# A change to a kernel

A Trainium2 kernel in raw Bass. Each change is traced through the code before it is run; then its result is given, and at the end why.

## The inputs

From the reference program:

~~~python
D_MODEL = 1024
BATCH = 1
SEQ = 128
DEPTH = 2
DEC_BATCH = 1
DEC_SEQ = 512
PAST_LEN = 128
GRID_W = 64
EPS = 1e-6
ROPE_THETA = 10000.0
QBLOCK = 128
NEG_INF = -1e30
NA_HEADS = 6
NA_DH = 64
NA_WIN_R = 8
NA_WIN_C = 16
NA_QB = NA_WIN_C
NA_KB = 2 * NA_WIN_C
NA_WIDTH = NA_HEADS * NA_DH
POOL_WINDOWS = (2, 4, 8, 16)
POOL_G = 64
POOL_WIDTH = POOL_G * len(POOL_WINDOWS)
MLA_HEADS = 6
MLA_NOPE = 64
MLA_ROPE = 32
MLA_QK = MLA_NOPE + MLA_ROPE
MLA_V = 64
MLA_Q_RANK = 256
MLA_KV_RANK = 128
MLA_WIDTH = MLA_HEADS * MLA_V
MIX_WIDTH = NA_WIDTH + POOL_WIDTH + MLA_WIDTH
IN_SPLITS = (NA_WIDTH, NA_WIDTH, NA_WIDTH, POOL_WIDTH, MLA_Q_RANK, MLA_KV_RANK, MLA_ROPE)
IN_WIDTH = sum(IN_SPLITS)
PEER_HEADS = 8
PEER_NKEYS = 128
PEER_NEXP = PEER_NKEYS * PEER_NKEYS
PEER_DKEY = 128
PEER_TOPK = 16
PEER_TOK_BLOCK = 128
kernel_name = 'hybrid_flow_backbone_step'
~~~

The reference program's inputs, by name, type and shape:

~~~text
x_prompt: float32 [1, 128, 1024]
x_sample: float32 [1, 512, 1024]
c: float32 [1, 1024]
cache_nat_k: float32 [1, 2, 128, 6, 64]
cache_nat_v: float32 [1, 2, 128, 6, 64]
cache_mla_ckv: float32 [1, 2, 128, 128]
cache_mla_krope: float32 [1, 2, 128, 32]
c_ctx: float32 [1024]
w_mod: float32 [2, 1024, 6144]
b_mod: float32 [2, 6144]
norm1: float32 [2, 1024]
norm2: float32 [2, 1024]
w_in: float32 [2, 1024, 1824]
na_q_norm: float32 [2, 64]
na_k_norm: float32 [2, 64]
na_rel_bias: float32 [2, 6, 15, 31]
pool_w: float32 [2, 4, 64, 64]
pool_scale: float32 [2, 256]
mla_cq_norm: float32 [2, 256]
mla_ckv_norm: float32 [2, 128]
mla_w_uq: float32 [2, 256, 6, 96]
mla_w_ukv: float32 [2, 128, 6, 128]
mla_q_norm: float32 [2, 96]
mla_k_norm: float32 [2, 96]
w_out: float32 [2, 1024, 1024]
peer_wq: float32 [2, 1024, 1024]
peer_subkeys: float32 [2, 2, 128, 64]
peer_u: float32 [2, 16384, 1024]
peer_v: float32 [2, 16384, 1024]
~~~

## The kernel

This version passes the check below. Parts that the changes do not touch are left out, as marked.

~~~python
import itertools
import numpy as np
import concourse.bass as bass
from concourse import mybir
from contextlib import ExitStack
P = 128
D = 1024
KC = D // P
LAYERS = 2
NB = 5
CTX = NB
NKB = NB + 1
GRID_W, ROWS, STRIP = 64, 8, 16
EPS = 1e-6
HEADS = 6
DH = 64
WIDTH = HEADS * DH
WIN_R, WIN_C = 8, 16
POOLS = (2, 4, 8, 16)
POOL_G = 64
POOL_W = POOL_G * len(POOLS)
QK, ROPE, KVR, QR = 96, 32, 128, 256
PH, NKEYS, TOPK = 8, 128, 16
# ... lines 24 to 26 left out
RB = (2 * WIN_R - 1) * (2 * WIN_C - 1)
RB_PAD = 64
RUN = (ROWS - 1) * (2 * WIN_C - 1) + SPAN
BIAS = 272
V_BMOD, V_N1, V_N2, V_CQ, V_CTX, V_C, V_END = 0, 48, 56, 64, 66, 74, 82
V_NQ, V_NK = 82, 83
G_NQ, G_NK, G_MQ, G_MK, G_CKV, G_POOL, G_END = 0, 64, 128, 224, 320, 448, 704
CHUNK = {f"m{i}": ("mod", 512 * i, 512) for i in range(12)}
CHUNK.update(A=("in", 0, WIDTH), B=("in", WIDTH, WIDTH), C=("in", 2 * WIDTH, WIDTH),
             D=("in", 3 * WIDTH, POOL_W + QR), E=("in", 3 * WIDTH + POOL_W + QR, KVR + ROPE),
             P0=("pool", 0, 0), P1=("pool", 1, 0), o0=("out", 0, 512), o1=("out", 512, 512),
             q0=("q", 0, 512), q1=("q", 512, 512))
SLOTS = 2
HEAD_SLOTS = ((0, "C", 0), (0, "o1", 0))
MOD_TILES = 4
GROUP = ((0,), (1, 2, 3, 4))
TAILS = ((0,), (1,), (2,), (3, 4))
# ... lines 44 to 46 left out
U_RING, V_RING, DIAGS = 4, 4, 7
# ... lines 48 to 74 left out
class Steps:
    def __init__(self, sem, steps):
        self.sem, self.no = sem, {step: i + 1 for i, step in enumerate(steps)}
    def at(self, step):
        return self.no[step]
    def done(self, step):
        return self.sem, self.no[step]
class Slots:
# ... lines 83 to 90 left out
    def fills(self, key):
        return self.full[self.slot(key)]
    def filled(self, key):
        return self.fills(key), self.no[key] // self.n + 1
class Banks:
    def __init__(self, full, free):
        self.full, self.free, self.n = full, free, len(full)
        self.at, self.turn, self.prior = {}, {}, {}
# ... lines 99 to 107 left out
        self.at[key], self.turn[key] = best, self.count[lead]
        self.prior[key] = [p for p in dict.fromkeys(self.latest[i] for i in best) if p is not None]
# ... lines 110 to 115 left out
    def fills(self, key):
        return self.full[self.lead(key)]
    def frees(self, key):
        return self.free[self.lead(key)]
    def filled(self, key):
        return self.full[self.lead(key)], self.turn[key]
    def freed(self, key):
        return self.free[self.lead(key)], self.turn[key]
def chunk_of(step):
    kind = step[0]
# ... lines 126 to 139 left out
    kind = step[0]
# ... lines 141 to 148 left out
def modulation(l, first, last):
    out = []
    for m in range(first, last):
        out += [("mrow", l, m)]
        out += [("mcol", l, m)] * (m not in (4, 5, 10, 11))
    return out
# ... lines 155 to 167 left out
def heads_of(l, blocks):
    n, last = len(blocks), blocks[-1] == GROUP[1][-1]
    keys = blocks + (CTX,) * last
    products = [(ch, l, b) for ch in "AB" for b in blocks]
    slots = []
    for i in range(len(products) + 2):
        slots += [[("tu", *k) for k in products[i - 2:i - 1] if i >= 2] + [("sc", *k) for k in products[i - 1:i] if i]
                  + [("pr", *k) for k in products[i:i + 1]]]
    out = [s for slot in slots[:-2] for s in slot] + [("ct", l)] * last
    ends = slots[-2:]
    later = [("pp", l, b) for b in GROUP[1] if last and pooled_later(l, b)]
    for i in range(n + len(keys) + 2):
        j = i - n
        out += [("us", l, b) for b in blocks[i - 2:i - 1] if i >= 2]
        out += [("ks", l, b) for b in keys[j - 2:j - 1] if j >= 2]
        out += [("cq", l, b) for b in blocks[i - 1:i] if i]
        out += [("ck", l, b) for b in keys[j - 1:j] if j >= 1]
        out += ends.pop(0) if ends else []
        out += [("pr", "D", l, b) for b in blocks[i:i + 1]]
        out += later[j:j + 1] if j >= 0 else []
        out += [("pr", "E", l, b) for b in blocks[j:j + 1] if j >= 0]
        out += [("up", l, b) for b in blocks[i - 1:i] if i]
        out += [("kp", l, b) for b in keys[j - 1:j] if j >= 1]
        out += [("sc", "D", l, b) for b in blocks[i:i + 1]]
        out += [("sc", "E", l, b) for b in blocks[j:j + 1] if j >= 0]
        out += [("pr", "C", l, b) for b in blocks[j - 2:j - 1] if j >= 2]
        out += [("uT", l, b) for b in blocks[i - 2:i - 1] if i >= 2]
        out += [("kT", l, b) for b in keys[j - 2:j - 1] if j >= 2]
        out += [("kv", l, b) for b in keys[j - 1:j] if j >= 1]
    return out
def pooling_of(l, grp):
    return [s for g in range(2) for s in [("pd", l, grp, g)] + [("py", l, g, b) for b in GROUP[grp]]]
def attention(l, items):
    out = []
    for i in range(len(items) + 2):
        if i < len(items):
            out += [("s", l, *items[i])]
        if 1 <= i <= len(items):
            out += [("pt", l, *items[i - 1])]
        if i >= 2:
            out += [("pv", l, *items[i - 2])]
    return out
def items_of(kind, blocks):
    return [(kind, b, h) for b in blocks for h in range(HEADS)]
def tail(l, t):
    blocks, out = TAILS[t], []
    n = len(blocks)
    out += [("ot", l, blocks[0])]
    for i in range(n + 1):
        if i < n:
            out += [("o", l, blocks[i], 0), ("o", l, blocks[i], 1)]
        if i:
            out += [("nT", "n2", l, blocks[i - 1])]
        if i < n:
            out += [("nx", "n2", l, blocks[i])]
        if i + 1 < n:
            out += [("ot", l, blocks[i + 1])]
    out += [("q", l, t, h) for h in range(PH)]
    return out
def blend(main, other):
    out, j = [], 0
    for i, step in enumerate(main):
        out += [step]
# ... lines 231 to 237 stand in the diff
        out += [("row", r)]
        past = r - V_LAG - 2
# ... lines 240 to 242 left out
def weave(first, end, mixer):
    total = sum(cost(s) for s in mixer)
    out, i, done, n = [], 0, 0.0, end - first
    for step in row_steps(first, end):
        out += [step]
        if step[0] != "row" or step[1] % TOPK == TOPK - 1:
            continue
        share = total * (step[1] - first + 1) / n
        while i < len(mixer) and done + cost(mixer[i]) / 2 <= share:
            done += cost(mixer[i])
            out += [mixer[i]]
            i += 1
# ... lines 255 to 263 stand in the diff
def sample_back(l):
    return attention(l, items_of("na", TAILS[3])) + tail(l, 3)
# ... lines 266 to 268 left out
def whole_order():
    square, turn = norm1(0, GROUP[0])
    end = tail(0, 0)
    heads = heads_of_prompt(0)
    first, second = heads[:heads.index(("sc", "E", 0, 0))], heads[heads.index(("sc", "E", 0, 0)):]
    attended = attention(0, items_of("na", GROUP[0]) + items_of("mla", GROUP[0]))
    cut = attended.index(("s", 0, "mla", 0, 0))
    plan = [("w0", 0), ("lv", 0), ("w0", 1), ("lxp",), ("w0", 2), ("w0", 3), ("vec", 0)]
    plan += modulation(0, 0, 2) + [("lg", 0), ("k0",), square] + modulation(0, 2, 4) + [("lx",), ("lgb", 0, 0), turn] + first
# ... lines 278 to 288 stand in the diff
    plan += weave(664, 640 + 94, modulation(1, 10, 12) + norm1(1, (3, 4)) + heads_of(1, (3, 4))
                  + first_sample_block(1))
    plan += weave(734, 858, sample_middle(1))
    plan += weave(858, 980, sample_back(1))
    plan += row_steps(980, ALL_ROWS + V_LAG + 2)
    return plan
def fills_of(step):
    kind = step[0]
    if kind == "vec":
# ... lines 298 to 305 stand in the diff
        return [(step[1:], 1, step if step[1] == "C" else ("sc", *step[1:]))]
    if kind == "tu":
        return [((step[1] + "t", *step[2:]), 1, step)]
    if kind == "ct":
# ... lines 310 to 320 left out
    if kind in ("uT", "kT"):
# ... lines 322 to 349 left out
def gain_at_turn(ch, b):
    return ch == "A" or ch == "B" and b > 0
def build(nc, x_prompt, x_sample, c, c_ctx, cache_nat_k, cache_nat_v, cache_mla_ckv, cache_mla_krope,
# ... lines 353 to 357 left out
    with ExitStack() as ctx:
        def sb(name, free, dt=f32, parts=P):
            return ctx.enter_context(nc.sbuf_tensor(name, [parts, free], dt))
        sems = {}
        def sem(name):
            if name not in sems:
                sems[name] = ctx.enter_context(nc.semaphore(name))
            return sems[name]
# ... lines 366 to 368 left out
        HO = sb("h_or_mixed", NB * D)
        NA = sb("na_qkv", 5376)
        ML = sb("mla_qkv_or_x_and_queries", 8832)
        RI = sb("expert_rows", (U_RING + V_RING) * D)
        PQ = sb("first_queries", PH * P)
# ... lines 374 to 386 stand in the diff
        ckvc = sb("cached_ckv", KVR)
        krope = sb("rope_keys", NKB * ROPE)
        sk_raw = sb("subkeys", P)
        ident = sb("ident", P)
# ... lines 391 to 398 stand in the diff
        stp = sb("stat_biased", 4 * 8)
# ... lines 400 to 413 left out
        def xb(b):
            if b < 2:
                return HO[:, 0:D] if b else XP[:, :]
            at = (0, 3840, 4864)[b - 2]
# ... lines 418 to 421 left out
        def pq_of(b):
            lo = (1024, 5888, 6912)[max(b - 2, 0)]
            at = PQ[:, :] if b < 2 else ML[:, lo:lo + D]
# ... lines 425 to 428 left out
        def chunk_view(no, n=512):
            s = slot_of[no]
            at = (RI if s >= SLOTS else WR)[:, s % SLOTS * KC * 512:(s % SLOTS + 1) * KC * 512]
# ... lines 432 to 452 left out
        def xn1(l, b):
            i = b % 2
            return u_ring[1 + i] if b and l == 0 else SC[:, D * i:D * (i + 1)]
        xn2 = SC[:, D:2 * D]
        pool_in = SC[:, 0:4 * POOL_W].rearrange("p (b n) -> p b n", b=4)
        sq = SC[:, 1024:1600]
        qnb = [SC[:, 1600 + 576 * i:1600 + 576 * (i + 1)] for i in range(3)]
        turned = SC[:, 3328:3520].rearrange("p (h e) -> p h e", h=HEADS)
        lat_T = SC[:, 3520:3776].rearrange("p (k t) -> p k t", k=2)
# ... lines 462 to 468 stand in the diff
            return (prob if item[0] or item[2] else head_prob)[item_no[item] % 2]
        def turned_probs(item):
            return (prob_T if item[0] or item[2] else head_prob_T)[item_no[item] % 2]
# ... lines 472 to 483 stand in the diff
        ropes = GB[:, 1920:1920 + 256].rearrange("p (b s n) -> p b s n", b=4, s=2)
        bias = GB[:, 0:HEADS * BIAS].rearrange("p (h n) -> p h n", h=HEADS)
# ... lines 486 to 490 left out
        plan = whole_order()
        when = {step: i for i, step in enumerate(plan)}
        assert len(when) == len(plan)
        def of_kind(*kinds):
            return [s for s in plan if s[0] in kinds]
        banks = Banks(family("bank_full", 4), family("bank_free", 4))
        for i, step in enumerate(plan):
            for key, n, until in fills_of(step):
                banks.place(key, n, i, when[until])
        def bank(key):
            return work[:, banks.lead(key), :]
# ... lines 502 to 507 left out
        for step in plan:
# ... lines 509 to 521 left out
        for key in qn_turns:
# ... lines 523 to 532 left out
        def prior(turns, key, n=1):
# ... lines 534 to 554 left out
        chunks, chunk_end = [], {}
        for step in plan:
            ch = chunk_of(step)
            if ch and ch not in chunk_end:
                chunks += [ch]
            if ch:
                chunk_end[ch] = step
        chunk_no = {ch: i for i, ch in enumerate(chunks)}
        last_in = [len(chunks)] * SLOTS + [chunk_no[ch] for ch in HEAD_SLOTS]
        slot_of, turn_of, slot_before, latest = [], [], [], [None] * len(last_in)
        for no in range(len(chunks)):
            free = [i for i in range(len(last_in)) if no <= last_in[i]]
            best = min(free, key=lambda i: when[chunk_end[chunks[latest[i]]]] if latest[i] is not None else -1)
            slot_before += [chunk_end[chunks[latest[best]]] if latest[best] is not None else None]
            turn_of += [slot_of.count(best)]
            slot_of += [best]
# ... lines 571 to 578 stand in the diff
        gate_bias_in = family("gate_bias_in", 2)
        cached_in, cached_v_in, small_in, bias_in = (
            sem(n) for n in ("cached_in", "cached_v_in", "small_in", "bias_in"))
        weights_in = family("weights_in", SLOTS + len(HEAD_SLOTS))
# ... lines 583 to 592 stand in the diff
        tokens_scaled = Steps(sem("tokens_scaled"), [s[1:] for s in of_kind("nx")])
        keys_scaled = Steps(sem("keys_scaled"), of_kind("ks"))
        gained = Steps(sem("gain_applied"), [k for s in plan for k in (
            [s[1:]] if s[0] == "sc" and s[1] != "D" and not gain_at_turn(s[1], s[3]) else [("uq", *s[1:])] if s[0] == "us" else
            [("ukv", *s[1:])] if s[0] == "ks" else [])])
        roped = Steps(sem("roped"), [("uq" if s[0] == "us" else "ukv", *s[1:]) for s in of_kind("us", "ks")
                                     if 1 <= s[2] < NB])
        rope_step = sem("rope_step")
        pool_in_ready = Steps(sem("pool_in_ready"), [s[2:] if s[0] == "pr" else s[1:] for s in of_kind("pr", "pp")
                                                             if s[0] == "pp" or s[1] == "D" and not pooled_later(*s[2:])])
        rope_keys = Steps(sem("rope_keys_copied"), [s[2:] for s in of_kind("pr") if s[1] == "E"])
        values_ready = Steps(sem("mla_values_ready"), [s[1:] for s in of_kind("kp")])
        assembled = Steps(sem("keys_assembled"), [s[1:] for s in of_kind("kv")])
        biased_items = [s[1:] for s in items if s[2] == "na" and s[3] > 0]
        bias_added = Steps(sem("bias_added"), biased_items)
        mask_added = Steps(sem("mask_added"), biased_items)
        maxima = Steps(sem("maxima_ready"), [s[1:] for s in items])
        inv_ready = Steps(sem("inv_sums_ready"), rss.turns)
# ... lines 611 to 670 left out
        def _(sp):
            def weights(no):
                l, name, _ = chunks[no]
# ... lines 674 to 677 left out
                if matrix == "pool":
                    dst, src = chunk_view(no), t_pool[:, 8 * first:8 * first + 8, :]
                else:
                    dst = chunk_view(no, n)
                    src = arrays[matrix][l, :, first:first + n].rearrange("(k p) n -> p k n", p=P)
                sp.dma_start(dst, src).then_inc(chunk_in(chunks[no])[0], 16)
# ... lines 684 to 694 stand in the diff
                             peer_subkeys[l].rearrange("p m k -> m p k")).then_inc(subkeys_in, 16)
            def load_prompt():
                sp.dma_start(XP[:, :], x_prompt).then_inc(xp_in, 16)
            def load_gains(l):
                if l:
                    sp.wait_ge(mask_added.sem, mask_added.at([k for k in biased_items if k[0] == l - 1][-1]))
                    sp.wait_ge(*banks.filled(("pv", l - 1, "na", NB - 1)))
                for a, n, src in ((G_NQ, DH, na_q_norm), (G_NK, DH, na_k_norm), (G_MQ, QK, mla_q_norm),
                                  (G_MK, QK, mla_k_norm), (G_CKV, KVR, mla_ckv_norm), (G_POOL, POOL_W, pool_scale)):
                    sp.dma_start(gains[:, a:a + n], src[l].partition_broadcast(P)).then_inc(gains_in, 16)
# ... lines 705 to 709 left out
            def load_gate_bias(l, which):
                if l:
                    sp.wait_ge(*x_updated.done(("fin", NB - 1) if which else ("o", 0, NB - 1, 1)))
                at = (3 * which + 2) * D
# ... lines 714 to 743 left out
            def load_bias(l):
                sp.wait_ge(*banks.filled(("ukv", l, CTX)))
                sp.wait_ge(*roped.done(("ukv", l, NB - 1)))
                for h in range(HEADS):
                    src = bass.AP(tensor=rel_bias.tensor, offset=RB_PAD + (l * HEADS + h) * RB - STRIP,
# ... lines 749 to 776 left out
            for step in plan:
# ... lines 778 to 782 left out
            sp.wait_ge(k_out, 16 * LAYERS)
            sp.wait_ge(v_out, 16 * LAYERS)
            sp.wait_ge(latent_out, 32 * LAYERS)
            for i in range(4):
                sp.wait_ge(x_stored[i], 16)
# ... lines 788 to 795 stand in the diff
            g.affine_select(out=ident[:, :], in_=ident[:, :], compare_op=ALU.not_equal, fill=1.0,
                            base=0, pattern=[[-1, P]], channel_multiplier=1).then_inc(setup, 1)
            for l in range(LAYERS):
                g.memset(skT[l][:, :], 0.0).then_inc(setup, 1)
            g.iota(iota_i[:, :], [[1, 16]], base=0, channel_multiplier=0).then_inc(setup, 1)
            pool.wait_ge(setup, IOTA_I)
            g.tensor_copy(iota[:, :], iota_i[:, :]).then_inc(setup, 1)
            g.tensor_tensor(pick[:, :], ident[:, 0:2], ident[:, 32:34], ALU.add).then_inc(picker, 1)
            for q in (2, 3):
                pool.wait_ge(picker, q - 1)
                g.tensor_tensor(pick[:, :], pick[:, :], ident[:, 32 * q:32 * q + 2], ALU.add).then_inc(picker, 1)
            def rstd(key, n, mul, add):
# ... lines 808 to 810 left out
                g.tensor_scalar(stat_cols(stp, key, n), stat_cols(stat, key, n), mul, add,
                                ALU.mult, ALU.add).then_inc(stat_biased, 1)
                pool.wait_ge(stat_biased, rstd_ready.at(key))
# ... lines 814 to 817 left out
            def project(ch, l, b):
                if ch != "C":
                    n, mul, add = {"A": (HEADS, 1.0, DH * EPS), "B": (HEADS, 1.0 / DH, EPS),
# ... lines 821 to 826 left out
            def rope(key):
# ... lines 828 to 833 left out
                for s in range(2):
                    src = v.rearrange("p h (a s i) -> p h a s i", a=2, s=2)[:, :, :, 1 - s, :]
# ... lines 836 to 851 left out
            def gather(table, buffer, row_in, row):
                col = row // TOPK % 4 * TOPK + row % TOPK
# ... lines 854 to 878 left out
            for step in plan:
# ... lines 880 to 882 left out
        def _(sc):
            a_ = nc.scalar
            def first_vectors(l):
                if l:
                    return
# ... lines 888 to 903 stand in the diff
            def norm(k, l, b):
                key = (k, l, b)
                stat_free(key)
                if k == "n2":
# ... lines 908 to 912 left out
                    src, junk = xb(b), xn2
                elif b == 0:
# ... lines 915 to 919 left out
                    src, junk = xb(0), HO[:, 0:D]
                else:
# ... lines 922 to 925 left out
                    if b > (1 if l else 2):
                        sc.wait_ge(*banks.filled(("n1", l, b - 2, 1)))
                    elif l:
                        sc.wait_ge(*banks.filled(("n2", 0, NB - 1, 1)))
                    if l and b > 2:
                        sc.wait_ge(*banks.filled(("o", l, 0, 1)))
                        sc.wait_ge(*banks.filled(("n2", l, 0, 1)))
                    src, junk = HO[:, b * D:(b + 1) * D], xn1(l, b)
                a_.activation(junk, src, ACT.Square, accum_out=stat_cols(stat, key, 1)).then_inc(stats.fills(key), 1)
            def mod_row_evac(l, m):
                key = ("r", l, m)
# ... lines 937 to 943 stand in the diff
                if k == "n1" and l and b:
                    sc.wait_ge(x_stored[b - 1], 16)
                sc.wait_ge(*mod_ready.done(("mcol", l, 3 if k == "n1" else 9)))
                sc.wait_ge(*banks.filled(key))
                for j in range(4):
# ... lines 949 to 955 stand in the diff
                    sc.wait_ge(*stats.filled(prior(sq_turns, key)))
            def project(ch, l, b):
                key = (ch, l, b)
                if ch == "C":
                    sc.wait_ge(*banks.filled(key))
                    a_.activation(v_na(b), bank(key)[:, 0:WIDTH], ACT.Copy).then_inc(banks.frees(key), 1)
                    return
                squares_free(key)
                if ch in "AB":
                    sc.wait_ge(*banks.filled(key))
                    a_.activation(sq[:, 0:WIDTH], bank(key)[:, 0:WIDTH], ACT.Square).then_inc(squares.sem, 1)
# ... lines 967 to 970 left out
                a_.activation(sq[:, 0:n], bank(key)[:, lo:lo + n], ACT.Square,
                              accum_out=stat_cols(stat, key, 1)).then_inc(stats.fills(key), 1)
            def turn(ch, l, b):
                key = (ch + "t", l, b)
                dst = qn_tile(b) if ch == "A" else kn_tile(b)[:, 0]
# ... lines 976 to 982 stand in the diff
                sc.wait_ge(v_out, 16 * (l + 1))
                sc.wait_ge(*banks.filled(key))
                a_.activation(kn_tile(CTX)[:, 0], bank(key)[:, 0:3 * P].rearrange("p (j t) -> p j t", j=3),
                              ACT.Copy).then_inc(banks.frees(key), 1)
# ... lines 987 to 989 left out
            def latent_queries(l, b):
                key = ("cqt", l, b)
                latent_free(("uq", l, b))
# ... lines 993 to 999 stand in the diff
                squares_free(key)
                sc.wait_ge(*banks.filled(key))
                a_.activation(sq.rearrange("p (a n) -> p a n", a=2), pair(key)[:, :, 0:288],
                              ACT.Square).then_inc(squares.sem, 1)
            def heads_evac(name, l, b, tile):
                for part, (h0, h1) in enumerate(((0, 4), (4, 6))):
                    key = (name, l, b, part)
                    sc.wait_ge(*banks.filled(key))
                    a_.activation(tile[:, h0:h1, :],
                                  bank(key)[0:QK, 0:(h1 - h0) * P].rearrange("p (h t) -> p h t", h=h1 - h0),
                                  ACT.Copy).then_inc(banks.frees(key), 1)
# ... lines 1011 to 1048 left out
            def exponentials(l, kind, b, h):
# ... lines 1050 to 1057 left out
                at = HEADS * rss.slot(rkey) + h
                src = bank(key) if n <= 512 else wide(key)
# ... lines 1060 to 1101 left out
            def gelu(unit):
                mine = slice(unit % 2 * TOPK, (unit % 2 + 1) * TOPK)
                sc.wait_ge(args_ready, unit + 1)
                a_.activation(gel[:, mine], arg[:, mine], ACT.Tanh,
                              scale=float(np.sqrt(2.0 / np.pi))).then_inc(gelu_ready, 1)
            def diagonal(row):
# ... lines 1108 to 1113 left out
                col, at = unit % 2 * TOPK + k, no % DIAGS
                a_.activation(diags[:, at * P:(at + 1) * P], ident[:, :], ACT.Copy,
                              scale=wgt[:, col:col + 1]).then_inc(diag_ready, 1)
            def expert_row(r):
# ... lines 1118 to 1127 left out
                if past >= 0 and past % BLOCK_ROWS == BLOCK_ROWS - 1:
# ... lines 1129 to 1134 left out
                    a_.activation(block_sum[:, :], acc[:, :], ACT.Copy).then_inc(sum_copied, 1)
# ... lines 1136 to 1140 left out
            for step in plan:
# ... lines 1142 to 1144 left out
        def _(dve):
            v_ = nc.vector
            def heads(ap, n=HEADS):
                return ap.rearrange("p (h e) -> p h e", h=n)
            def vectors(l):
                if l == 0:
                    for i in range(4):
                        v_.memset(work[:, i, :], 0.0).then_inc(work_cleared, 1)
# ... lines 1153 to 1159 stand in the diff
                key = ("subk", l)
                dve.wait_ge(*banks.filled(key))
# ... lines 1162 to 1185 stand in the diff
                key, which = ("r", l, m), int(m > 5)
                row = gate_rows[:, which * D + (m % 2) * 512:which * D + (m % 2) * 512 + 512]
# ... lines 1188 to 1190 left out
                v_.scalar_tensor_tensor(out=row, in0=row, scalar=quarter, in1=bank(key), op0=ALU.mult,
                                        op1=ALU.add).then_inc(banks.frees(key), 1)
            def norm(k, l, b):
                key = (k, l, b)
                dve.wait_ge(*rstd_ready.done(key))
                if k == "n2":
                    dst, src = xn2, xb(b)
                elif b == 0:
                    dst, src = xn1(l, 0), xb(0)
                else:
                    dst, src = xn1(l, b), HO[:, b * D:(b + 1) * D]
                v_.tensor_scalar(dst, src, stat_cols(rst, key, 1), None, ALU.mult).then_inc(tokens_scaled.sem, 1)
            def norm_evac(k, l, b):
                key = (k, l, b, 0)
                cnd, a0 = min(b, 1), 0 if k == "n1" else 32
                if k == "n1" and l and b:
                    dve.wait_ge(x_stored[b - 1], 16)
                dve.wait_ge(*mod_ready.done(("mcol", l, 3 if k == "n1" else 9)))
                dve.wait_ge(*banks.filled(key))
# ... lines 1210 to 1216 stand in the diff
                if stats.before(key):
                    dve.wait_ge(*rstd_ready.done(stats.before(key)))
                v_.tensor_reduce(stat_cols(stat, key, HEADS), view, AX.X, ALU.add).then_inc(stats.fills(key), 1)
# ... lines 1220 to 1255 left out
            def scale(ch, l, b):
# ... lines 1257 to 1275 left out
            def scale_queries(l, b):
                key = ("uq", l, b)
                q = heads(qn(key))
                ps = pair(key)[:, :, 0:288].rearrange("p a (h e) -> p a h e", h=3)
# ... lines 1280 to 1286 left out
            def assemble(l, b):
# ... lines 1288 to 1290 left out
                ps = pair(key)[:, :, 0:WIDTH].rearrange("p a (h e) -> p a h e", h=3)
# ... lines 1292 to 1310 left out
            def pooled(l, g, b):
                key = ("py", l, g, b)
                a0 = WIDTH + 2 * POOL_G * g
# ... lines 1314 to 1355 left out
            def head_values(l, kind, b, h):
# ... lines 1357 to 1359 left out
                at = HEADS * rss.slot(rkey)
# ... lines 1361 to 1363 left out
                a0 = b * D + (0 if kind == "na" else WIDTH + POOL_W)
# ... lines 1365 to 1385 left out
            def topk(unit):
# ... lines 1387 to 1399 left out
                src = [tk["scores"][:, p * NKEYS:(p + 1) * NKEYS] for p in range(2)]
                left = [tk["left"][:, p * NKEYS:(p + 1) * NKEYS] for p in range(2)]
                sv = [tk["sv"][:, 16 * p:16 * p + 16] for p in range(2)]
                si = [tk["si"].bitcast(u32)[:, 16 * p:16 * p + 16] for p in range(2)]
# ... lines 1404 to 1421 left out
                step(v_.tensor_tensor(tk["cand"].rearrange("p (a b) -> p a b", a=16), s0, s1, ALU.add))
                yield
                after_step()
                tv, tj = tk["tv"], tk["tj"].bitcast(u32)
# ... lines 1426 to 1430 left out
                step(v_.tensor_copy(tk["sif"], tk["si"].bitcast(u32)))
# ... lines 1432 to 1458 left out
                step(v_.tensor_reduce(tk["pick"], hot3, AX.X, ALU.add))
# ... lines 1460 to 1513 left out
            def add_row(row):
                unit, k = divmod(row, TOPK)
                col = unit % 2 * TOPK + k
# ... lines 1517 to 1528 left out
            def expert_row(r):
# ... lines 1530 to 1536 left out
                if r < ALL_ROWS:
# ... lines 1538 to 1540 left out
                    col = unit % 2 * TOPK + k
# ... lines 1542 to 1566 left out
        def _(pe):
            t_ = nc.tensor
            def empty(key):
                for old in banks.before(key):
                    pe.wait_ge(*banks.freed(old))
                return bank(key)
            def transposes(key, views):
                dst = empty(key)
                for j, v in enumerate(views):
                    n = v.shape[1]
                    ins = t_.transpose(dst[0:n, j * P:(j + 1) * P], v, ident[:, :])
                ins.then_inc(banks.fills(key), 1)
            def vectors(l):
                if l == 0:
# ... lines 1581 to 1587 stand in the diff
                x_ = xn2 if k == "n2" else xn1(l, b)
                pe.wait_ge(*tokens_scaled.done((k, l, b)))
                for hf in range(2):
                    transposes((k, l, b, hf), [x_[:, (4 * hf + j) * P:(4 * hf + j + 1) * P] for j in range(4)])
            def mod_rows(l, m):
                ch, key = (l, f"m{m}", 0), ("r", l, m)
                wt, dst = chunk_view(chunk_no[ch]), empty(key)
                if l == 0:
                    pe.wait_ge(silu_done, 1)
                pe.wait_ge(*chunk_in(ch))
                cond = sct[:, :].rearrange("p (c k) -> p k c", c=2)
                for kk in range(KC):
                    q = kk % MOD_TILES
                    ins = t_.matmul(dst[32 * q:32 * q + 2, :], cond[:, kk, :], wt[:, kk, :], start=kk < MOD_TILES,
# ... lines 1602 to 1618 stand in the diff
                wt, dst = chunk_view(chunk_no[ch]), empty(key)
                pe.wait_ge(*chunk_in(ch))
                if name == "A":
                    pe.wait_ge(*banks.freed(("n1", l, b, 0)))
                    pe.wait_ge(*banks.freed(("n1", l, b, 1)))
                for kk in range(KC):
                    ins = t_.matmul(dst[:, lo:n], hT(b, kk), wt[:, kk, lo:n], start=kk == 0, stop=kk == KC - 1)
                ins.then_inc(banks.fills(key), 1)
            def pool_part(l, b):
                key, ch = ("pp", l, b), (l, "D", 1)
                wt, dst = chunk_view(chunk_no[ch]), empty(key)
# ... lines 1630 to 1632 left out
                ins.then_inc(banks.fills(key), 1)
            def turn(ch, l, b):
                key = (ch, l, b)
                pe.wait_ge(*(banks.freed(key) if gain_at_turn(ch, b) else gained.done(key)))
# ... lines 1637 to 1717 left out
            def scores(l, kind, b, h):
# ... lines 1719 to 1736 left out
                if kind == "mla":
                    lhs, n, tile, pick = qm_tile(b)[:, h, :], QK, km_tile, h
                else:
                    lhs, n, tile, pick = qn_tile(b)[lo:lo + DH, h // 2, :], DH, kn_tile, h // 2
# ... lines 1741 to 1781 left out
            def gate(which, l, b, j):
# ... lines 1783 to 1785 left out
                at = which * D + j * 512
# ... lines 1787 to 1823 left out
            def expert_row(r):
# ... lines 1825 to 1831 left out
                if 0 <= row < ALL_ROWS and not added_by_dve(row):
# ... lines 1833 to 1837 left out
                    at = (summed.at(row) - 1) % DIAGS
# ... lines 1839 to 1863 left out
    at = (np.arange(ROWS)[None, :, None] * GRID_W + np.arange(4)[:, None, None] * STRIP
          + np.arange(STRIP)[None, None, :]).reshape(-1)
# ... lines 1866 to 1877 left out
        key = (s - 1) * STRIP + np.arange(SPAN)
# ... lines 1879 to 1924 left out
~~~

## The check

Each version is built for the chip and then run in the instruction-level simulator with its race detector on. The run must end, and the outputs must be finite and agree with the reference within bounds. A version can fail by a data race, a semaphore race, a deadlock, NaN or inf, wrong values, a read of memory that it has not written, or a refusal by the build. The simulator fills memory that was never written with NaN and refuses most reads of bytes that still belong to an earlier tile.

## Change 1, to the kernel above

~~~diff
--- before.py
+++ after.py
@@ -231,7 +231,7 @@
         while j < len(other) and (j + 1) * len(main) <= (i + 1) * len(other):
             out += [other[j]]
             j += 1
-    return out + other[j:]
+    return out + list(other[j:])
 def row_steps(first, end):
     out = []
     for r in range(first, end):
@@ -255,9 +255,9 @@
     return out + mixer[i:]
 def prompt_attention(l):
     return attention(l, items_of("mla", GROUP[0]) + items_of("na", GROUP[0]))
-def first_sample_block(l):
+def first_sample_block(l, other=()):
     return ([("lb", l)] + pooling_of(l, 1) + [("lX", l, 1)]
-            + attention(l, items_of("mla", TAILS[1]) + items_of("na", TAILS[1])) + tail(l, 1))
+            + blend(attention(l, items_of("mla", TAILS[1]) + items_of("na", TAILS[1])), other) + tail(l, 1))
 def sample_middle(l):
     return (attention(l, items_of("mla", TAILS[2] + TAILS[3])) + [("lX", l, b) for b in TAILS[2] + TAILS[3]]
             + attention(l, items_of("na", TAILS[2])) + tail(l, 2))
@@ -278,11 +278,14 @@
     plan += [("lc", 0)] + blend(blend(second, attended[:cut]), norm1(0, GROUP[1])) + [("lgb", 0, 1)]
     plan += blend(attended[cut:], modulation(0, 4, 10))
     plan += [("lcv", 0)] + end[:-PH] + first_units(end[-PH:])
-    plan += weave(0, 92, heads_of(0, GROUP[1]) + first_sample_block(0))
+    heads = heads_of(0, GROUP[1])
+    cut = heads.index(("ct", 0))
+    plan += weave(0, 92, blend(heads[:cut], [("lv", 1), ("vec", 1)] + modulation(1, 0, 4)) + heads[cut:]
+                  + first_sample_block(0, modulation(1, 6, 10)))
     plan += weave(92, 218, modulation(0, 10, 12) + sample_middle(0))
     plan += weave(218, 340, sample_back(0))
-    plan += [("lv", 1), ("vec", 1), ("lg", 1), ("lc", 1), ("lgb", 1, 0)]
-    plan += weave(340, 408, modulation(1, 0, 10))
+    plan += [("lg", 1), ("lc", 1), ("lgb", 1, 0)]
+    plan += weave(340, 408, modulation(1, 4, 6))
     plan += weave(408, 592, norm1(1, (0, 1, 2)) + heads_of(1, (0, 1, 2)) + pooling_of(1, 0) + prompt_attention(1)
                   + tail(1, 0) + [("lcv", 1)])
     plan += row_steps(592, 640 + 24) + [("lgb", 1, 1)]
@@ -298,8 +301,8 @@
         return [(("vec", step[1]), 1, step), (("subk", step[1]), 1, step)]
     if kind == "mrow":
         return [(("r", step[1], step[2]), 1, step)]
-    if kind == "mcol" and step[2] in (0, 6):
-        return [(("mc", step[1], "n1" if step[2] == 0 else "n2"), 1, ("mcol", step[1], step[2] + 3))]
+    if kind == "mcol":
+        return [(step, 1, step)]
     if kind == "nT":
         return [((*step[1:], hf), 1, step) for hf in range(2)]
     if kind == "pr":
@@ -374,13 +377,14 @@
         WR = sb("weight_ring", SLOTS * KC * 512)
         SC = sb("scratch", 3776)
         GB = sb("bias_or_small_weights", 2304)
-        TK = sb("topk", 1283)
+        TK = sb("topk", 771)
         diags = sb("weight_diagonals", DIAGS * P)
         block_sum = sb("block_sum", D)
+        mod_row = sb("mod_row", 512)
         gate_rows = sb("gate_rows", 2 * D)
-        rows = [sb(f"vec_rows{l}", P) for l in range(LAYERS)]
+        rows = sb("vec_rows", P)
         skT = [sb(f"subkeys_t{l}", 2 * NKEYS) for l in range(LAYERS)]
-        cols = sb("vec_cols", P)
+        cols = [sb(f"vec_cols{l}", V_NK + 1) for l in range(LAYERS)]
         gains = sb("gains", G_END)
         poolw = sb("pool_weights", POOL_W)
         ckc = sb("cached_na_k", WIDTH)
@@ -391,8 +395,8 @@
         mpp = sb("prompt_pooling", 4 * P)
         masks = sb("masks", 4 * SPAN)
         sct = sb("silu_cond", 2 * KC)
-        AB = sb("mod_cols", 4 * 16)
-        abt = sb("mod_tmp", 16)
+        AB = [sb(f"mod_cols{l}", 4 * 16) for l in range(LAYERS)]
+        abt = sb("mod_tmp", 8)
         half = sb("minus_half", 8)
         pick = sb("quarter_picker", 2)
         stat = sb("stat_sums", 4 * 8)
@@ -462,7 +466,6 @@
         d_T = [SC[0:POOL_G, 1024:1024 + 2 * n].rearrange("p (g t) -> p g t", g=2) for n in (P, 4 * P)]
         prob = [SC[:, 640 * i:640 * (i + 1)] for i in range(2)]
         prob_T = [SC[:, 1280 + 640 * i:1280 + 640 * (i + 1)].rearrange("p (k q) -> p k q", k=5) for i in range(2)]
-        mod_row = SC[:, 2560:3072]
         head_prob = [RI[:, P * i:P * (i + 1)] for i in range(2)]
         head_prob_T = [RI[:, P * (2 + i):P * (3 + i)].rearrange("p (k q) -> p k q", k=1) for i in range(2)]
         def probs(item):
@@ -472,12 +475,13 @@
         o_T = SC[:, 0:D].rearrange("p (k t) -> p k t", k=KC)
         gated = SC[:, 2048:2560]
         tk, t_o = {}, 512
-        for name, n in (("cand", 256), ("left2", 256), ("sv", 32), ("si", 32), ("sif", 32), ("tv", 16), ("tj", 16),
+        for name, n in (("sv", 32), ("si", 32), ("sif", 32), ("tv", 16), ("tj", 16),
                         ("ab", 32), ("abf", 32), ("pick", 32), ("ex", 16), ("flat", 16), ("nmx", 1), ("sum", 1),
                         ("inv", 1)):
             tk[name] = TK[:, t_o:t_o + n]
             t_o += n
-        assert t_o == 1283
+        assert t_o == 771
+        tk["cand"], tk["left2"] = TK[:, 0:256], TK[:, 256:512]
         tk["scores"], tk["left"], tk["hot"] = TK[:, 0:256], TK[:, 256:512], TK[:, 0:512]
         w_uq = GB[:, 0:1152].rearrange("p (k n) -> p k n", k=2)
         w_ukv = GB[:, 1152:1920]
@@ -571,8 +575,6 @@
             latest[best] = no
         next_chunk = {step: no for no, step in enumerate(slot_before) if step}
         assert len(next_chunk) == len(chunks) - len(last_in)
-        ends = [when[chunk_end[ch]] for ch in chunks]
-        assert all(ends[i] < ends[i + 1] for i in range(len(ends) - 1))
         xp_in, xs_in, vectors_in, subkeys_in, gains_in, const_in = (
             sem(n) for n in ("x_prompt_in", "x_sample_in", "vectors_in", "subkeys_in", "gains_in", "const_in"))
         x_in, x1_in = sem("x_to_norm_in"), sem("x_sample_first_in")
@@ -583,10 +585,10 @@
         k_out, v_out, latent_out, y_out = (sem(n) for n in ("k_out", "v_out", "latent_out", "y_out"))
         x_stored = family("x_stored", 4)
         setup = sem("setup")
-        ROWS_CLEARED, IDENT_CLEARED, IDENTITY, SKT_CLEARED, IOTA_I, SET_UP = 2, 3, 5, 7, 8, 9
+        ROWS_CLEARED, IDENT_CLEARED, IDENTITY, SKT_CLEARED, IOTA_I, SET_UP = 1, 2, 4, 6, 7, 8
         work_cleared, picker = sem("work_cleared"), sem("picker_step")
         silu_done, vec_cols = sem("silu_done"), sem("vec_cols")
-        mod_ready = Steps(sem("mod_cols_ready"), [s for s in of_kind("mcol") if s[2] in (3, 9)])
+        mod_ready = Steps(sem("mod_cols_ready"), of_kind("mcol"))
         squares = Steps(sem("squares_ready"), [k for k in sq_turns if k[0] in ("A", "B", "uq", "ukv")])
         stat_biased = sem("stat_biased")
         rstd_ready = Steps(sem("rstd_ready"), stat_turns)
@@ -684,11 +686,12 @@
             def load_vectors(l):
                 if l == 0:
                     return
+                sp.wait_ge(*banks.filled(("vec", l - 1)))
                 for a, n, src in ((V_BMOD, 48, b_mod[l]), (V_N1, KC, norm1[l]), (V_N2, KC, norm2[l]),
                                   (V_CQ, 2, mla_cq_norm[l]), (V_CTX, KC, c_ctx), (V_C, KC, c)):
-                    sp.dma_start(rows[l][a:a + n, :], src.rearrange("(j p) -> j p", p=P)).then_inc(vectors_in, 16)
+                    sp.dma_start(rows[a:a + n, :], src.rearrange("(j p) -> j p", p=P)).then_inc(vectors_in, 16)
                 for a, src in ((V_NQ, na_q_norm[l]), (V_NK, na_k_norm[l])):
-                    sp.dma_start(rows[l][a:a + 1, :].rearrange("o (h e) -> o h e", h=2),
+                    sp.dma_start(rows[a:a + 1, :].rearrange("o (h e) -> o h e", h=2),
                                  src.partition_broadcast(2).unsqueeze(0)).then_inc(vectors_in, 16)
                 sp.wait_ge(*banks.filled(("subk", l - 1)))
                 sp.dma_start(sk_raw[:, :].rearrange("m (p k) -> m p k", p=2),
@@ -788,8 +791,7 @@
         @block.gpsimd
         def _(pool):
             g = nc.gpsimd
-            for l in range(LAYERS):
-                g.memset(rows[l][:, :], 0.0).then_inc(setup, 1)
+            g.memset(rows[:, :], 0.0).then_inc(setup, 1)
             g.memset(ident[:, :], 0.0).then_inc(setup, 1)
             g.memset(half[:, :], -0.5).then_inc(setup, 1)
             pool.wait_ge(setup, IDENT_CLEARED)
@@ -888,16 +890,16 @@
                 sc.wait_ge(setup, ROWS_CLEARED)
                 for a, n, src in ((V_BMOD, 48, b_mod[l]), (V_N1, KC, norm1[l]), (V_N2, KC, norm2[l]),
                                   (V_CQ, 2, mla_cq_norm[l]), (V_CTX, KC, c_ctx), (V_C, KC, c)):
-                    sc.dma_start(rows[l][a:a + n, :], src.rearrange("(j p) -> j p", p=P)).then_inc(vectors_in, 16)
+                    sc.dma_start(rows[a:a + n, :], src.rearrange("(j p) -> j p", p=P)).then_inc(vectors_in, 16)
                 for a, src in ((V_NQ, na_q_norm[l]), (V_NK, na_k_norm[l])):
-                    sc.dma_start(rows[l][a:a + 1, :].rearrange("o (h e) -> o h e", h=2),
+                    sc.dma_start(rows[a:a + 1, :].rearrange("o (h e) -> o h e", h=2),
                                  src.partition_broadcast(2).unsqueeze(0)).then_inc(vectors_in, 16)
                 sc.dma_start(sk_raw[:, :].rearrange("m (p k) -> m p k", p=2),
                              peer_subkeys[l].rearrange("p m k -> m p k")).then_inc(subkeys_in, 16)
             def vectors(l):
                 if l == 0:
                     sc.wait_ge(vec_cols, 1)
-                    a_.activation(sct[:, :], cols[:, V_CTX:V_END], ACT.Silu).then_inc(silu_done, 1)
+                    a_.activation(sct[:, :], cols[l][:, V_CTX:V_END], ACT.Silu).then_inc(silu_done, 1)
             def stat_free(key):
                 if stats.before(key):
                     sc.wait_ge(*rstd_ready.done(stats.before(key)))
@@ -937,7 +939,7 @@
                 if m in (4, 5, 10, 11):
                     return
                 sc.wait_ge(*banks.filled(key))
-                a_.activation(mod_row, bank(key), ACT.Copy).then_inc(banks.frees(key), 1)
+                a_.activation(mod_row[:, :], bank(key), ACT.Copy).then_inc(banks.frees(key), 1)
             def norm_evac(k, l, b):
                 key = (k, l, b, 1)
                 cnd, a0 = min(b, 1), 0 if k == "n1" else 32
@@ -949,7 +951,7 @@
                     kk = 4 + j
                     ga, sh = a0 + 2 * kk + cnd, a0 + 16 + 2 * kk + cnd
                     ins = a_.activation(hT(b, kk), bank(key)[:, j * P:(j + 1) * P], ACT.Identity,
-                                        bias=AB[:, sh:sh + 1], scale=AB[:, ga:ga + 1])
+                                        bias=AB[l][:, sh:sh + 1], scale=AB[l][:, ga:ga + 1])
                 ins.then_inc(banks.frees(key), 1)
             def squares_free(key):
                 if prior(sq_turns, key):
@@ -976,7 +978,7 @@
                 sc.wait_ge(*banks.filled(key))
                 gain = V_NQ if ch == "A" else V_NK
                 a_.activation(dst, bank(key)[:, 0:3 * P].rearrange("p (j t) -> p j t", j=3), ACT.Copy,
-                              scale=cols[:, gain:gain + 1] if gain_at_turn(ch, b) else 1.0
+                              scale=cols[l][:, gain:gain + 1] if gain_at_turn(ch, b) else 1.0
                               ).then_inc(banks.frees(key), 1)
             def cached_turn(l):
                 key = ("ct", l)
@@ -993,7 +995,7 @@
                 sc.wait_ge(*banks.filled(key))
                 for j in range(2):
                     ins = a_.activation(lat_T[:, j, :], bank(key)[:, j * P:(j + 1) * P], ACT.Copy,
-                                        scale=cols[:, V_CQ + j:V_CQ + j + 1])
+                                        scale=cols[l][:, V_CQ + j:V_CQ + j + 1])
                 ins.then_inc(banks.frees(key), 1)
             def queries_up(l, b):
                 key = ("uq", l, b)
@@ -1153,7 +1155,7 @@
                     dve.wait_ge(setup, SET_UP)
                 key = ("vec", l)
                 dve.wait_ge(*banks.filled(key))
-                v_.tensor_copy(cols[:, :], bank(key)[:, 0:P]).then_inc(banks.frees(key), 1)
+                v_.tensor_copy(cols[l][:, :], bank(key)[:, 0:V_NK + 1]).then_inc(banks.frees(key), 1)
                 if l == 0:
                     dve.wait_ge(*banks.freed(key))
                     dve.sem_inc(vec_cols, 1)
@@ -1162,24 +1164,27 @@
                 v_.tensor_copy(skT[l][0:64, 0:NKEYS], bank(key)[0:64, 0:P])
                 v_.tensor_copy(skT[l][64:P, NKEYS:], bank(key)[64:P, 0:P]).then_inc(banks.frees(key), 1)
             def mod_cols(l, m):
-                if m not in (3, 9):
-                    return
-                k = "n1" if m == 3 else "n2"
-                key = ("mc", l, k)
-                a0, jsh, g0 = (0, 0, V_N1) if k == "n1" else (32, 3 * KC, V_N2)
+                key, second = ("mcol", l, m), 4 * (m % 2)
+                a0, jsh, g0 = (0, 0, V_N1) if m < 4 else (32, 3 * KC, V_N2)
                 dve.wait_ge(*banks.freed(("vec", l)))
                 dve.wait_ge(*banks.filled(key))
-                ps = bank(key)
                 def col(j):
-                    return cols[:, j:j + KC].unsqueeze(2).broadcast_to([P, KC, 2])
+                    return cols[l][:, j + second:j + second + 4].unsqueeze(2).broadcast_to([P, 4, 2])
                 def two(ap):
                     return ap.rearrange("p (j c) -> p j c", c=2)
-                v_.tensor_tensor(two(AB[:, a0 + 16:a0 + 32]), two(ps[:, 0:16]), col(V_BMOD + jsh), ALU.add)
-                v_.tensor_tensor(two(abt[:, :]), two(ps[:, 16:32]), col(V_BMOD + jsh + KC),
-                                 ALU.add).then_inc(banks.frees(key), 1)
+                ps = two(bank(key)[:, 0:8])
+                if m % 6 < 2:
+                    v_.tensor_tensor(two(AB[l][:, a0 + 16 + 2 * second:a0 + 24 + 2 * second]), ps, col(V_BMOD + jsh),
+                                     ALU.add).then_inc(banks.frees(key), 1)
+                    dve.wait_ge(*banks.freed(key))
+                    dve.sem_inc(mod_ready.sem, 1)
+                    return
+                if mod_ready.at(key) > 1:
+                    dve.wait_ge(mod_ready.sem, mod_ready.at(key) - 1)
+                v_.tensor_tensor(two(abt[:, :]), ps, col(V_BMOD + jsh + KC), ALU.add).then_inc(banks.frees(key), 1)
                 dve.wait_ge(*banks.freed(key))
-                v_.scalar_tensor_tensor(out=two(AB[:, a0:a0 + 16]), in0=two(abt[:, :]), scalar=1.0,
-                                        in1=col(g0), op0=ALU.add, op1=ALU.mult).then_inc(mod_ready.sem, 1)
+                v_.scalar_tensor_tensor(out=two(AB[l][:, a0 + 2 * second:a0 + 8 + 2 * second]), in0=two(abt[:, :]),
+                                        scalar=1.0, in1=col(g0), op0=ALU.add, op1=ALU.mult).then_inc(mod_ready.sem, 1)
             def gate_row(l, m):
                 if m not in (4, 5, 10, 11):
                     return
@@ -1210,7 +1215,7 @@
                 for kk in range(4):
                     ga, sh = a0 + 2 * kk + cnd, a0 + 16 + 2 * kk + cnd
                     ins = v_.tensor_scalar(hT(b, kk), bank(key)[:, kk * P:(kk + 1) * P],
-                                           AB[:, ga:ga + 1], AB[:, sh:sh + 1], ALU.mult, ALU.add)
+                                           AB[l][:, ga:ga + 1], AB[l][:, sh:sh + 1], ALU.mult, ALU.add)
                 ins.then_inc(banks.frees(key), 1)
             def head_sums(key, view):
                 dve.wait_ge(*squares.done(key))
@@ -1581,7 +1586,7 @@
                     pe.wait_ge(setup, IDENTITY)
                     pe.wait_ge(work_cleared, 4)
                 pe.wait_ge(vectors_in, 128 * (l + 1))
-                transposes(("vec", l), [rows[l][:, :]])
+                transposes(("vec", l), [rows[:, :]])
                 pe.wait_ge(subkeys_in, 16 * (l + 1))
                 transposes(("subk", l), [sk_raw[:, :]])
             def block_turn(k, l, b):
@@ -1602,17 +1607,14 @@
                                     stop=kk >= KC - MOD_TILES, tile_position=(0, 32 * q))
                 ins.then_inc(banks.fills(key), 1)
             def mod_columns(l, m):
-                k, j = ("n1", m) if m < 4 else ("n2", m - 6)
-                key = ("mc", l, k)
-                dst = empty(key) if j == 0 else bank(key)
+                key = ("mcol", l, m)
+                dst = empty(key)
                 pe.wait_ge(picker, 3)
                 pe.wait_ge(*banks.freed(("r", l, m)))
                 for g in range(4):
-                    col = (4 * j + g) * 2
-                    ins = t_.matmul(dst[:, col:col + 2], mod_row[:, g * P:(g + 1) * P], pick[:, :], start=True,
+                    ins = t_.matmul(dst[:, 2 * g:2 * g + 2], mod_row[:, g * P:(g + 1) * P], pick[:, :], start=True,
                                     stop=True)
-                if j == 3:
-                    ins.then_inc(banks.fills(key), 1)
+                ins.then_inc(banks.fills(key), 1)
             def project(name, l, b):
                 key, ch = (name, l, b), (l, name, pass_of(l, b))
                 n, lo = CHUNK[name][2], POOL_W if name == "D" and pooled_later(l, b) else 0
~~~

### Trace

1. The diff, in order.
- `blend` wraps the remainder in `list`. `first_sample_block` takes `other` and blends it into its attention.
- Plan: `lv 1`, `vec 1` and modulation(1,0..3) move into the layer-0 sample heads. Modulation(1,6..9) moves into the first sample block, and (1,4..5) stays at rows 340-408.
- `fills_of`: each `mcol` takes its own bank.
- SBUF: TK 1283→771, a separate `mod_row`, one `rows`, and two each of `cols` and `AB`. `abt` goes 16→8, and `cand` and `left2` move onto TK 0:512.
- The assertion on chunk ends goes. `setup` counts drop by one. `mod_ready` counts all `mcol` steps.
- SP waits for `("vec", l - 1)` before loading `rows`.
- ACT and DVE use `cols[l]` and `AB[l]`. `mod_cols` and `mod_columns` work once per `m`.

2. Do the default `()` and the tuple slice break list addition? `out + list(other[j:])` gives a list. With `len(other)` = 0 the while loop never runs. Closed.

3. Do the setup constants match the increments? rows memset 1, ident 2, half 3, affine_select 4, two skT memsets 5 and 6, iota 7, tensor_copy 8. The constants read 1, 2, 4, 6, 7, 8. All match.

4. Is `rows` overwritten too soon? Layer 0 has six DMAs plus two, 8 × 16 = 128 on `vectors_in`. PE waits for 128, transposes, then raises the fill of `("vec", 0)`. SP waits for that before the layer-1 DMAs, so those increments cannot meet the first wait. Layer 1 waits for 256. Rows 84 to 127 keep the memset zeros, and each load covers 0 to 83. `sk_raw` keeps its wait for `("subk", 0)`. The reuse is ordered.

5. Does `cols[l]` hold what is read? It has V_NK + 1 = 84 columns, copied from `bank(key)[:, 0:V_NK + 1]`. The highest reader is V_NK = 83, and the Silu reads 66:82. Layer 1 has its own tensor, so early `vec 1` cannot disturb layer-0 turns that still read V_NQ, V_NK or V_CQ.

6. Index arithmetic of `mod_cols`.
- m=0: second 0, shift columns AB 16:24, biases 0:4.
- m=1: second 4, AB 24:32, biases 4:8.
- m=2: `m % 6` = 2, biases 8:12, gain 48:52, output AB 0:8.
- m=3: biases 12:16, gain 52:56, output 8:16.
- m=6: a0 = 32, biases 24:28, AB 48:56.
- m=9: second 4, biases 36:40, gain 60:64, AB 40:48.
The readers use `a0 + 2 * kk + cnd` and 16 more, which agrees. PE writes columns 0:8 of the bank in four pairs, and `two(bank(key)[:, 0:8])` reads exactly these.

7. Counts of `mod_ready`. Plan order gives (0,0..3) = 1..4, (0,6..9) = 5..8, (1,0..3) = 9..12, (1,6..9) = 13..16. Could the `sem_inc` of m=6 (the fifth) arrive before the increment attached to the multiply of m=3 (the fourth)? The Trainium skill warns that a sequencer instruction does not wait for engine completion. Here `dve.wait_ge(*banks.freed(key))` precedes it and needs the add of m=6 complete. The skill calls the Vector queue strict FIFO, and that add stands behind the multiply. The order 4, 5 holds. The same holds at 8, 9 and 12, 13.

8. Is `abt` overwritten while read? At m=3 the wait is for value 3, which the m=2 multiply raises on completion. At m=8 the wait is for 6, which covers m=3. The multiply itself waits for the freed bank, so its read of `abt` follows the write. Consumers wait for `("mcol", l, 3)` or 9, which are the last of their groups.

9. Can ACT overwrite `mod_row` while PE reads it? For m=1, ACT waits for `("r", l, 1)` filled. That comes from matmuls issued behind the column matmuls of m=0. The skill states that matmuls complete in program order. `blend` keeps the order of `mrow` and `mcol`. Formerly the buffer lay at SC 2560:3072; now nothing shares it, so prob_T and qnb data are safe from the earlier placement.

10. PSUM stale rows: ACT evacuates all 128 partitions, with only rows 32q and 32q+1 written. `work` is memset at start and later holds finite scores; `pick` has zeros there. NEG_INF is finite, so zero times it is zero. `start=True` on each of the four column matmuls clears bits only, and none accumulates across them.

11. Chunk ring without the assertion. The blended head part has 21 main and 10 other steps. m0 comes after main 7, while A's last projection is main 9, so the chunk ends are indeed not monotone. Does a third live chunk appear? A and m0 hold the two slots. m1 takes m0's slot after 7, B takes A's after 9 with first use at 12, m2 follows m1 (11), m3 follows m2 (15), D follows m3 (19), E follows B (21). Each load trigger precedes its first use, and triggers stay in chunk order. In the first sample block the attention uses no weight chunk in CHUNK by name, so m6..m9 go through before o0. The old assertion was stricter than needed.

12. Banks and blocking. Heads hold at most two projections besides a transient `r` or `mcol` key. In attention a row bank waits for ACT exponentials, whose producing scores are earlier in PE order. No backward dependency is visible, though `place` and the `s` lifetime are left out. `cost` for `lv` and `vec` is left out too.

13. TK sizes: 96 + 32 + 96 + 32 + 3 = 259, plus 512 = 771. Does `cand` at 0:256 destroy live scores? The printed order uses scores and left for sv and si, then writes cand, then after a wait takes tv and tj, then copies sif, and the hot reduction comes later. `hot` already lay over scores and left, so a writer of the next scores already has to follow hot, which follows cand. The index steps between are left out, but nothing printed reads scores after cand.

14. Space: -512 + 512 - 128 + 40 + 64 - 8 = -32 floats per partition. It shrinks.

15. Gate rows: m=4, 5 stay after `("lgb", 1, 0)`, and 10, 11 are unmoved, so gates of layer 0 are not overwritten early.

16. Weighing: no fault follows from the printed lines. The riskiest new access is the reuse of `rows`, closed by `sp.wait_ge(*banks.filled(("vec", l - 1)))`; the `cand` overlay and bank placement rest partly on left-out lines. The forecast is a pass.

Verdict before the run: it passes the check (chance of passing: 82 in 100).

### Result

The version passed the check.

## Why change 1 passed

A near version failed with a data race:

~~~text
RaceCondition: Single-core race (core 0)
WRITE(mod_tmp) without proper synchronization with prior op READ(mod_tmp) which is DVE instruction #12, but this WRITE is only synchronized with DVE instructions through #11.
Prior Instruction I-16005 : DVE TensorScalarPtr wait:S[bank_free3]>=2 out=[dt.float32@mod_cols0_set:[[64, 128], [1, 8]]] in=[dt.float32@mod_tmp_set:[[8, 128], [1, 8]], 1, dt.float32@vec_cols0_set+48:[[84, 128], [1, 4], [0, 2]]] op0=AluOpType.add reverse0=False op1=AluOpType.mult reverse1=False apply_transpose=False is_tensor_scalar_addr=False is_scalar_tensor_tensor=True is_tensor_tensor_scan=False negate_second_output=False  update:S[mod_cols_ready]++1
[cut]
~~~

From that version to this one:

~~~diff
--- before.py
+++ after.py
@@ -232,5 +232,5 @@
             out += [other[j]]
             j += 1
-    return out + other[j:]
+    return out + list(other[j:])
 def row_steps(first, end):
     out = []
@@ -256,7 +256,7 @@
 def prompt_attention(l):
     return attention(l, items_of("mla", GROUP[0]) + items_of("na", GROUP[0]))
-def first_sample_block(l):
+def first_sample_block(l, other=()):
     return ([("lb", l)] + pooling_of(l, 1) + [("lX", l, 1)]
-            + attention(l, items_of("mla", TAILS[1]) + items_of("na", TAILS[1])) + tail(l, 1))
+            + blend(attention(l, items_of("mla", TAILS[1]) + items_of("na", TAILS[1])), other) + tail(l, 1))
 def sample_middle(l):
     return (attention(l, items_of("mla", TAILS[2] + TAILS[3])) + [("lX", l, b) for b in TAILS[2] + TAILS[3]]
@@ -279,6 +279,8 @@
     plan += blend(attended[cut:], modulation(0, 4, 10))
     plan += [("lcv", 0)] + end[:-PH] + first_units(end[-PH:])
-    early = [("lv", 1), ("vec", 1)] + modulation(1, 0, 4) + modulation(1, 6, 10)
-    plan += weave(0, 92, blend(heads_of(0, GROUP[1]), early) + first_sample_block(0))
+    heads = heads_of(0, GROUP[1])
+    cut = heads.index(("ct", 0))
+    plan += weave(0, 92, blend(heads[:cut], [("lv", 1), ("vec", 1)] + modulation(1, 0, 4)) + heads[cut:]
+                  + first_sample_block(0, modulation(1, 6, 10)))
     plan += weave(92, 218, modulation(0, 10, 12) + sample_middle(0))
     plan += weave(218, 340, sample_back(0))
@@ -1178,4 +1180,6 @@
                     dve.sem_inc(mod_ready.sem, 1)
                     return
+                if mod_ready.at(key) > 1:
+                    dve.wait_ge(mod_ready.sem, mod_ready.at(key) - 1)
                 v_.tensor_tensor(two(abt[:, :]), ps, col(V_BMOD + jsh + KC), ALU.add).then_inc(banks.frees(key), 1)
                 dve.wait_ge(*banks.freed(key))
~~~

The easiest place to break is `abt`, a single eight-column buffer that consecutive half-chunks now reuse. For m=2, an add writes `abt` and `scalar_tensor_tensor` reads it. For m=3, the next add overwrites it. The add's own waits, for the `vec` bank and for its filled PSUM bank, do not cover the m=2 read.

The new `dve.wait_ge(mod_ready.sem, mod_ready.at(key) - 1)` does. `mod_ready.at` is 4 for m=3, so the wait is for 3, which the m=2 multiply raises on completion.

The near version lacks this wait. Its message names the pair's first member: I-16005 writes `mod_cols0_set`, reads `mod_tmp_set` and takes gains at `vec_cols0_set+48`, which is m=2. The later write is not named; likely it is the m=3 add. The message supplies the deciding rule: a same-engine write must be synchronized with the earlier read, and here it reached only DVE #11 against #12.

The old kernel used `abt` once for m=3 and once for m=9. In layer 0, `norm_evac` on DVE waited for the m=3 `mod_ready` count between them.

The trace in hindsight. The forecast was right. Step 8 decided it: it took the m=2 multiply and the m=3 add, and closed the overwrite with the wait for 3. One remark in step 9 is wrong, without effect on the verdict: `prob_T` ends at SC column 2560, where the old `mod_row` began, so of the two buffers it names only `qnb` overlapped the earlier placement. The counts hold on recount: 21 main and 10 other steps, m0 to m3 after main 7, 11, 15 and 19, 771 for TK, and -32 floats. Step 16 named `rows` as the riskiest access, though the near run shows `abt` was at least as exposed. Step 7 took completion order from a strict FIFO queue, together with the wait for the add of m=6. Steps 11, 12 and 13 rested partly on left-out lines; the pass settles them for the simulator only. The chip was not run.

To carry over. When a step that fills and drains one scratch buffer is split into several closely spaced steps, check that each new write waits for an increment that covers the previous reader's completion, or follows an explicit drain, even on the same engine.
